# First convolution tap moved from ScalarE to VectorE for later blocks, and a new cross-engine order for the hand-over from block 0 to block 1

A Trainium2 kernel in raw Bass, reviewed for correctness before it was run.

## The reference

~~~python
import jax, jax.numpy as jnp
from jax import lax
import numpy as np
D_MODEL = 1024
BATCH = 1
SEQ = 2048
DEPTH = 1
DEC_BATCH = 1
DEC_SEQ = 64
PAST_LEN = 4096
CHUNK = 64
D_MIX = D_MODEL
ATTN_HEADS = 8
ATTN_KV_HEADS = 2
HEAD_DIM = 64
ATTN_GROUP = ATTN_HEADS // ATTN_KV_HEADS
ATTN_DIM = ATTN_HEADS * HEAD_DIM
KV_DIM = ATTN_KV_HEADS * HEAD_DIM
WINDOW = 128
GLA_HEADS = 4
GLA_DK = 32
GLA_DV = 64
GLA_KDIM = GLA_HEADS * GLA_DK
GLA_VDIM = GLA_HEADS * GLA_DV
GLA_LOWRANK = 16
GLA_TAU = 16.0
CONV_DIM = D_MIX - ATTN_DIM - GLA_VDIM
CONV_WIDTH = 31
NORM_EPS = 1e-6
NEG_INF = -1e30
IN_SPLITS = (ATTN_DIM, KV_DIM, KV_DIM, ATTN_DIM,
             GLA_KDIM, GLA_KDIM, GLA_VDIM, GLA_VDIM, GLA_LOWRANK,
             CONV_DIM, CONV_DIM, CONV_DIM)
IN_COLS = 2832
kernel_name = 'hybrid_streaming_encoder_step'
def rmsnorm(x, g):
    xf = x.astype(jnp.float32)
    xf = xf * lax.rsqrt(jnp.mean(xf * xf, axis=-1, keepdims=True) + NORM_EPS)
    return (xf * g.astype(jnp.float32)).astype(x.dtype)
def layernorm(x, g, b):
    xf = x.astype(jnp.float32)
    mu = jnp.mean(xf, axis=-1, keepdims=True)
    var = jnp.mean(jnp.square(xf - mu), axis=-1, keepdims=True)
    y = (xf - mu) * lax.rsqrt(var + NORM_EPS) * g.astype(jnp.float32) + b.astype(jnp.float32)
    return y.astype(x.dtype)
def alibi_slopes():
    h = jnp.arange(1, ATTN_HEADS + 1, dtype=jnp.float32)
    return jnp.exp2(-8.0 * h / ATTN_HEADS)
def band_attention(q, k_all, v_all, sinks, q_pos0):
    B, L = q.shape[0], q.shape[1]
    C = min(CHUNK, L)
    N = L // C
    band = WINDOW + C
    idx = (jnp.arange(N) * C)[:, None] + jnp.arange(band)[None, :]
    kb = k_all[:, idx].astype(jnp.float32)
    vb = v_all[:, idx].astype(jnp.float32)
    qb = q.astype(jnp.float32).reshape(B, N, C, ATTN_KV_HEADS, ATTN_GROUP, HEAD_DIM)
    q_pos = q_pos0 + jnp.arange(L).reshape(N, C)
    k_pos = q_pos0 - WINDOW + idx
    valid = k_pos >= 0
    s = jnp.einsum('bnqhgd,bnkhd->bnhgqk', qb, kb) * (HEAD_DIM ** -0.5)
    dist = jnp.abs(q_pos[:, :, None] - k_pos[:, None, :]).astype(jnp.float32)
    slopes = alibi_slopes().reshape(ATTN_KV_HEADS, ATTN_GROUP)
    s = s - slopes[None, None, :, :, None, None] * dist[None, :, None, None, :, :]
    s = jnp.where(valid[None, :, None, None, None, :], s, NEG_INF)
    sink = sinks.astype(jnp.float32).reshape(ATTN_KV_HEADS, ATTN_GROUP)[None, None, :, :, None, None]
    m = jnp.maximum(jnp.max(s, axis=-1, keepdims=True), sink)
    p = jnp.exp(s - m)
    w = p / (jnp.sum(p, axis=-1, keepdims=True) + jnp.exp(sink - m))
    o = jnp.einsum('bnhgqk,bnkhd->bnqhgd', w, vb)
    return o.reshape(B, L, ATTN_DIM).astype(q.dtype)
def gla_chunked(q, k, v, log_a, s0):
    B, L, H, _ = q.shape
    DV = v.shape[-1]
    C = min(CHUNK, L)
    N = L // C
    def to_blocks(t):
        return t.astype(jnp.float32).reshape(B, N, C, H, t.shape[-1]).swapaxes(0, 1)
    causal = jnp.tril(jnp.ones((C, C), dtype=bool))
    def step(S, inp):
        qc, kc, vc, gc = inp
        b = jnp.cumsum(gc, axis=1)
        b_last = b[:, -1:]
        q_t = qc * jnp.exp(b)
        k_t = kc * jnp.exp(-b)
        A = jnp.where(causal, jnp.einsum('bthd,bshd->bhts', q_t, k_t), 0.0)
        o = jnp.einsum('bhts,bshv->bthv', A, vc) + jnp.einsum('bthd,bhdv->bthv', q_t, S)
        k_end = kc * jnp.exp(b_last - b)
        S = jnp.exp(b_last[:, 0])[..., None] * S + jnp.einsum('bshd,bshv->bhdv', k_end, vc)
        return S, o
    S, o = lax.scan(step, s0.astype(jnp.float32), (to_blocks(q), to_blocks(k), to_blocks(v), to_blocks(log_a)))
    o = o.swapaxes(0, 1).reshape(B, L, H, DV)
    return o.astype(v.dtype), S
def mixer_layer(x, q_pos0, k_hist, v_hist, gla_s0, conv_hist,
                norm_g, w_in, q_g, k_g, sinks, gla_w_up, gla_b, gla_g,
                conv_w, conv_b, ln_g, ln_b, w_pw, b_pw, w_out):
    B, L, _ = x.shape
    h = rmsnorm(x, norm_g)
    proj = h @ w_in
    offsets = [int(o) for o in np.cumsum(IN_SPLITS)[:-1]]
    aq, ak, av, ag, gq, gk, gv, gg, glr, cv, cgl, cg = jnp.split(proj, offsets, axis=-1)
    q = rmsnorm(aq.reshape(B, L, ATTN_HEADS, HEAD_DIM), q_g)
    k = rmsnorm(ak.reshape(B, L, ATTN_KV_HEADS, HEAD_DIM), k_g)
    v = av.reshape(B, L, ATTN_KV_HEADS, HEAD_DIM)
    k_all = jnp.concatenate([k_hist.astype(k.dtype), k], axis=1)
    v_all = jnp.concatenate([v_hist.astype(v.dtype), v], axis=1)
    y_attn = band_attention(q, k_all, v_all, sinks, q_pos0) * jax.nn.silu(ag)
    new_k = k_all[:, -WINDOW:]
    new_v = v_all[:, -WINDOW:]
    log_a = jax.nn.log_sigmoid((glr @ gla_w_up + gla_b).astype(jnp.float32)) / GLA_TAU
    o, s_fin = gla_chunked(gq.reshape(B, L, GLA_HEADS, GLA_DK) * (GLA_DK ** -0.5),
                           gk.reshape(B, L, GLA_HEADS, GLA_DK),
                           gv.reshape(B, L, GLA_HEADS, GLA_DV),
                           log_a.reshape(B, L, GLA_HEADS, GLA_DK), gla_s0)
    y_gla = rmsnorm(o, gla_g).reshape(B, L, GLA_VDIM) * jax.nn.silu(gg)
    u = cv * jax.nn.sigmoid(cgl)
    u_all = jnp.concatenate([conv_hist.astype(u.dtype), u], axis=1)
    c = lax.conv_general_dilated(u_all, conv_w[:, None, :].astype(u_all.dtype), window_strides=(1,),
                                 padding='VALID', dimension_numbers=('NWC', 'WIO', 'NWC'),
                                 feature_group_count=CONV_DIM) + conv_b
    c = jax.nn.silu(layernorm(c, ln_g, ln_b)) @ w_pw + b_pw
    y_conv = c * jax.nn.silu(cg)
    new_conv = u_all[:, -(CONV_WIDTH - 1):]
    y = jnp.concatenate([y_attn, y_gla.astype(y_attn.dtype), y_conv.astype(y_attn.dtype)], axis=-1) @ w_out
    return x + y.astype(x.dtype), new_k, new_v, s_fin, new_conv
def setup_inputs(seed: int = 0) -> dict:
    key = jax.random.key(seed)
    ks = jax.random.split(key, 24)
    f32 = jnp.float32
    nrm = lambda k, shape, scale: jax.random.normal(k, shape, f32) * scale
    win_rows = min(WINDOW, PAST_LEN)
    return {
        'x_prompt': nrm(ks[0], (BATCH, SEQ, D_MODEL), 1.0),
        'x_sample': nrm(ks[1], (DEC_BATCH, DEC_SEQ, D_MODEL), 1.0),
        'cache_k': nrm(ks[2], (DEPTH, DEC_BATCH, win_rows, ATTN_KV_HEADS, HEAD_DIM), 1.0),
        'cache_v': nrm(ks[3], (DEPTH, DEC_BATCH, win_rows, ATTN_KV_HEADS, HEAD_DIM), 0.5),
        'state_gla': nrm(ks[4], (DEPTH, DEC_BATCH, GLA_HEADS, GLA_DK, GLA_DV), 0.5),
        'state_conv': nrm(ks[5], (DEPTH, DEC_BATCH, CONV_WIDTH - 1, CONV_DIM), 0.5),
        'norm_gain': 1.0 + nrm(ks[6], (DEPTH, D_MODEL), 0.05),
        'w_in': nrm(ks[7], (DEPTH, D_MODEL, IN_COLS), D_MODEL ** -0.5),
        'q_norm_gain': 1.0 + nrm(ks[8], (DEPTH, HEAD_DIM), 0.05),
        'k_norm_gain': 1.0 + nrm(ks[9], (DEPTH, HEAD_DIM), 0.05),
        'attn_sinks': nrm(ks[10], (DEPTH, ATTN_HEADS), 0.5),
        'gla_w_gate_up': nrm(ks[11], (DEPTH, GLA_LOWRANK, GLA_KDIM), GLA_LOWRANK ** -0.5),
        'gla_b_gate': nrm(ks[12], (DEPTH, GLA_KDIM), 0.1),
        'gla_norm_gain': 1.0 + nrm(ks[13], (DEPTH, GLA_DV), 0.05),
        'conv_w': nrm(ks[14], (DEPTH, CONV_WIDTH, CONV_DIM), CONV_WIDTH ** -0.5),
        'conv_b': nrm(ks[15], (DEPTH, CONV_DIM), 0.02),
        'conv_ln_gain': 1.0 + nrm(ks[16], (DEPTH, CONV_DIM), 0.05),
        'conv_ln_bias': nrm(ks[17], (DEPTH, CONV_DIM), 0.02),
        'conv_w_pw': nrm(ks[18], (DEPTH, CONV_DIM, CONV_DIM), CONV_DIM ** -0.5),
        'conv_b_pw': nrm(ks[19], (DEPTH, CONV_DIM), 0.02),
        'w_out': nrm(ks[20], (DEPTH, D_MIX, D_MODEL), D_MIX ** -0.5),
    }
def reference(x_prompt, x_sample, cache_k, cache_v, state_gla, state_conv,
              norm_gain, w_in, q_norm_gain, k_norm_gain, attn_sinks,
              gla_w_gate_up, gla_b_gate, gla_norm_gain,
              conv_w, conv_b, conv_ln_gain, conv_ln_bias, conv_w_pw, conv_b_pw, w_out):
    bp = x_prompt.shape[0]
    zk = jnp.zeros((bp, WINDOW, ATTN_KV_HEADS, HEAD_DIM), x_prompt.dtype)
    zs = jnp.zeros((bp, GLA_HEADS, GLA_DK, GLA_DV), jnp.float32)
    zc = jnp.zeros((bp, CONV_WIDTH - 1, CONV_DIM), x_prompt.dtype)
    yp, ys = x_prompt, x_sample
    pk, pv, ps, pc, sk, sv, ss, sc = [], [], [], [], [], [], [], []
    for l in range(DEPTH):
        params = (norm_gain[l], w_in[l], q_norm_gain[l], k_norm_gain[l], attn_sinks[l],
                  gla_w_gate_up[l], gla_b_gate[l], gla_norm_gain[l],
                  conv_w[l], conv_b[l], conv_ln_gain[l], conv_ln_bias[l], conv_w_pw[l], conv_b_pw[l], w_out[l])
        yp, a, b, c, d = mixer_layer(yp, 0, zk, zk, zs, zc, *params)
        pk.append(a); pv.append(b); ps.append(c); pc.append(d)
        ys, a, b, c, d = mixer_layer(ys, PAST_LEN, cache_k[l], cache_v[l], state_gla[l], state_conv[l], *params)
        sk.append(a); sv.append(b); ss.append(c); sc.append(d)
    return (yp, ys, jnp.stack(pk), jnp.stack(pv), jnp.stack(ps), jnp.stack(pc),
            jnp.stack(sk), jnp.stack(sv), jnp.stack(ss), jnp.stack(sc))
_drawn_inputs = setup_inputs
def setup_inputs(seed=0):
    import zlib
    import numpy as np
    out = dict(_drawn_inputs(seed))
    spreads = {}
    factors = {'q_norm_gain': 23.857,
     'attn_sinks': 57.84,
     'gla_norm_gain': 3.987,
     'conv_b': 8.0,
     'conv_ln_gain': 5.26,
     'conv_ln_bias': 28.061,
     'conv_b_pw': 8.0}
    for name, (base, spread) in spreads.items():
        noise = np.random.default_rng([zlib.crc32(name.encode()), seed]).standard_normal(out[name].shape)
        drawn = base * np.exp(spread * noise) if base else spread * noise
        out[name] = __import__('jax').numpy.asarray(drawn.astype(out[name].dtype))
    for name, factor in factors.items():
        out[name] = (out[name] * factor).astype(out[name].dtype)
    return out
~~~

## The kernel before

This version passed the check below.

Parts that the change does not touch are left out, as marked.

~~~python
from contextlib import ExitStack
import numpy as np
import concourse.bass as bass
from concourse import mybir
ALU = mybir.AluOpType
ACT = mybir.ActivationFunctionType
AX = mybir.AxisListType
F32 = mybir.dt.float32
F32R = mybir.dt.float32r
BF16 = mybir.dt.bfloat16
U16 = mybir.dt.uint16
U32 = mybir.dt.uint32
P = 128
D = 1024
KT = D // P
SEQ = 2048
DEC = 64
CHUNK = 64
TILES = SEQ // P + 1
LAST = TILES - 1
HEADS, KVH, HD = 8, 2, 64
GROUP = HEADS // KVH
GH, GK, GV, LR = 4, 32, 64, 16
CW = 31
HIST = CW - 1
CD = 256
CJ = CD // P
EPS = 1e-6
NEG = -1e30
ATT = HEADS * HD
PAIRS = HEADS // 2
BAND = 3 * CHUNK
AQ, AKV, AG = (0, 512), (512, 256), (768, 512)
GQK, GVC, GGC, GLR = (1280, 256), (1536, 256), (1792, 256), (2048, 16)
CV, CGL, CG = (2064, 256), (2320, 256), (2576, 256)
CHUNKS_A = [[AQ], [AKV], [AG]]
CHUNKS_B = [[CGL, CV], [GLR, GVC], [GGC, CG], [GQK]]
WIDTH_A = [sum(w for _, w in c) for c in CHUNKS_A]
WIDTH_B = [sum(w for _, w in c) for c in CHUNKS_B]
NB = SEQ // 256
WIDE = 256 + DEC
END = NB
CONV = (0, 3, 16, 18, 22, 30, 33, 36, 40, 42, 45, 48)
CONV_END = (0, 4, 24, 28, 34, 48, 52, 56, 62, 62, 62, 62)
U0, U1 = HIST, HIST + 256 + HIST
UB = U1 + DEC
STAGES = 4
STAGE_AT = (0, 512, 1280, 1792)
P_DVE, P_ACT = (0, 1, 2, 4, 6), (3, 5, 7)
INS = ["x_prompt", "x_sample", "cache_k", "cache_v", "state_gla", "state_conv", "norm_gain", "w_in",
       "q_norm_gain", "k_norm_gain", "attn_sinks", "gla_w_gate_up", "gla_b_gate", "gla_norm_gain",
       "conv_w", "conv_b", "conv_ln_gain", "conv_ln_bias", "conv_w_pw", "conv_b_pw", "w_out"]
OUTS = [(1, SEQ, D), (1, DEC, D), (1, 1, P, KVH, HD), (1, 1, P, KVH, HD), (1, 1, GH, GK, GV), (P, CJ, HIST),
        (1, 1, P, KVH, HD), (1, 1, P, KVH, HD), (1, 1, GH, GK, GV), (P, CJ, HIST)]
PARAMS, N_PARAMS = {}, 0
# ... lines 56 to 77 left out
def groups(b):
    if b < 0 or b >= NB:
        return []
    return [(0, 0, 256, (0, 1)), (1, 256, DEC, (2,))] if b == 0 else [(b + 1, 0, 256, (0, 1))]
def groups_before(b):
    return 0 if b <= 0 else b + 1
def tiles(b):
# ... lines 85 to 100 left out
SLOT = slots()
# ... lines 102 to 113 left out
ORDER = banks()
BANK = {s: n % 3 for n, s in enumerate(ORDER)}
# ... lines 116 to 126 left out
W_OUT = KT * sum(WIDTH_B[:3])
W_COLS = W_OUT + 4 * D
def build(nc, ins, consts, x_T, outs):
# ... lines 130 to 132 left out
    xs = nc.dram_tensor("x_normed_scratch", (TILES, P, KT, P), F32, kind="Internal").ap()
    yp, ys, pk_o, pv_o, ps_o, pc_o, sk_o, sv_o, ss_o, sc_o = outs
    es = ExitStack()
    def sb(name, shape, dt=F32, ctx=es):
        return ctx.enter_context(nc.sbuf_tensor(name, shape, dt))
    def sem(name):
        return es.enter_context(nc.semaphore(name))
    with es:
# ... lines 141 to 167 left out
        half = ea.enter_context(nc.sbuf_tensor("half", [P, 832], F32))
# ... lines 169 to 257 left out
        T = [es.enter_context(nc.psum_tensor(f"T{i}", [P, 512], F32)) for i in range(3)]
        J = [es.enter_context(nc.psum_tensor(f"J{i}", [P, 512], F32)) for i in range(3)]
        S = [es.enter_context(nc.psum_tensor(f"S{i}", [P, 512], F32)) for i in range(2)]
# ... lines 261 to 283 left out
        A, B = Pass("a", CHUNKS_A, (0, 1, 2)), Pass("b", CHUNKS_B, (0, 1, 2, 3))
# ... lines 285 to 322 left out
        oT_psum, yg_ready, yg_hi, yg_lo = sem("gla_oT_psum"), sem("gla_y_ready"), sem("gla_y_hi"), sem("gla_y_lo")
        th_ready, u_ready, hist_ready, conv_step = (sem("tanh_ready"), sem("u_ready"), sem("hist_ready"),
                                                   sem("conv_step"))
        gate_raw, gate_mul, gate_done = sem("gate_raw_ready"), sem("gate_multiplied"), sem("gate_ready_b")
        cT_psum, bn_step, ln_mean, ln_r, cn_ready = (sem("cT_psum"), sem("ln_step"), sem("ln_mean"), sem("ln_rinv"),
                                                    sem("conv_normed"))
        cnT_psum, cl_ready, cth_ready, cs_ready = (sem("cnT_psum"), sem("ln_affine_ready"), sem("conv_tanh"),
                                                  sem("conv_silu"))
        pw_psum, yc_ready, yc_hi, yc_lo = sem("pw_psum"), sem("conv_y_ready"), sem("conv_y_hi"), sem("conv_y_lo")
        N_CONSTS_A, N_CONSTS_B = 16 * 5, 2 * 16
# ... lines 333 to 382 left out
                                                   ALU.subtract).then_inc(ps.wlo, 1)
                else:
                    nc.vector.tensor_tensor(lo, src, f(hi), ALU.subtract).then_inc(ps.wlo, 1)
        def x_rows(src_p, src_s, t, cols=slice(0, D)):
            if t.fixed and t.n == LAST:
                return src_s[0, 0:DEC, cols], DEC
            return src_p[0, bass.ds(t.n * P, P), cols], P
        def tokens(t):
            return DEC if t.n == LAST else P
        def taken(t, c):
            return A.taken[c], t.n + (2 if t.n == LAST else 1)
        def chunks_of(t):
            return (0,) if t.n == LAST else (0, 1)
        def own_units(t, units):
            return [u for u in units if u % 2 in chunks_of(t)]
        def y_low_at(at):
            return WIDE + (at + DEC) % WIDE
        def x_slot(ps, t):
            return t.par if ps is A else 1 - t.par
        def load_x_tokens(t):
            need(nc.sync, x_squared, t.n)
            src, rows = x_rows(io["x_prompt"], io["x_sample"], t)
            nc.sync.dma_start(xtok[0:rows, :], src).then_inc(x_token, 16)
            if t.n == LAST:
                nc.sync.dma_start(xtok[DEC:P, :], src).then_inc(x_token, 16)
        def load_x(t):
            need(nc.sync, x_stored[t.par], 16 * t.half)
            src, rows = (xT_s[:, :, :], DEC) if t.n == LAST else (xT_p[t.n], P)
            nc.sync.dma_start(xraw[t.par][:, :, 0:rows], src).then_inc(A.x_loaded[t.par], 16)
        def load_x_half(i):
            ks = half_of_k(i)
# ... lines 414 to 434 left out
        def pair_cols(b, i):
            return slice(i * P, i * P + (DEC if i == 2 else P))
        def split_pair_hi(b, i):
            if b == 0 and i < 2:
                nc.scalar.wait_ge(A.x_loaded[i], 16 * ((TILES + 1 - i) // 2 + 1))
# ... lines 440 to 444 left out
            nc.scalar.activation(xbh[:, :, cols], raw_pair(b)[:, :, cols], ACT.Copy).then_inc(xb_hi, 1)
        def split_pair_lo(b, i):
            nc.vector.wait_ge(xb_hi, tile_no(b, i) + 1)
            cols = pair_cols(b, i)
# ... lines 449 to 871 left out
        def _(act):
            act.wait_ge(first_consts, 16)
            def glu_tanh(b, j):
                n = SLOT["cgl", b, j]
                act.wait_ge(slot_done, n + 1)
                need(act, u_ready, 2 * b + j)
                nc.scalar.activation(th[:, 0:width(b)], bank_of("cgl", b, j)[:, 0:width(b)], ACT.Tanh, scale=0.5).then_inc(
                    th_ready, 1)
            def body_a(t):
# ... lines 881 to 1033 left out
            def take_v(b, i):
# ... lines 1035 to 1041 left out
                nc.scalar.activation(gvt[dst, i, :], bank_of("gv", b, i)[src, LR:LR + 256], ACT.Copy).then_inc(gv_taken, 1)
            def first_tap(b):
                frames = UB - HIST if b == 0 else 256
                act.wait_ge(params_ready, 2 + CJ * b)
                act.wait_ge(u_ready, 2 * b + 2)
                act.wait_ge(hist_ready, b + 1)
                need(act, cT_psum, groups_before(b))
                for j in range(CJ):
                    nc.scalar.activation(acc[:, j, 0:frames], ub[b % 2][:, j, 0:frames], ACT.Identity,
                                         scale=cwh[:, j, 0:1], bias=convp[:, 0, j:j + 1]).then_inc(params_ready, 1)
            def take_gate(b, n):
                at, w = 4 * b + n, width(b)
# ... lines 1054 to 1059 left out
                else:
                    need(act, yc_ready, groups_before(b - 1))
                nc.scalar.activation(graw[n % 2][:, 0:w], bank_of("gg" if n < 2 else "cg", b, n % 2)[:, 0:w], ACT.Copy)
                nc.scalar.activation(dst, bank_of("gg" if n < 2 else "cg", b, n % 2)[:, 0:w], ACT.Tanh, scale=0.5).then_inc(gate_raw, 1)
# ... lines 1064 to 1098 left out
            def conv_silu(g):
# ... lines 1100 to 1103 left out
                act.wait_ge(cnT_psum, gi + 1)
                need(act, yc_lo, groups_before(max(gi - 1, 0)))
                for j in range(CJ):
                    nc.scalar.activation(cl[:, j, off:off + w], bank[:, j * 256:j * 256 + w], ACT.Identity,
                                         scale=convp[:, 1, j:j + 1], bias=convp[:, 2, j:j + 1]).then_inc(cl_ready, 1)
                act.wait_ge(cl_ready, 2 * gi + 2)
                nc.scalar.activation(cth[:, :, off:off + w], cl[:, :, off:off + w], ACT.Tanh, scale=0.5).then_inc(
                    cth_ready, 1)
            def ln_scale(g):
                gi, _, w, own = g
                rows = slice(0, min(w, P))
                bank = T[2] if own == (2,) else S[0]
                act.wait_ge(ln_r, gi + 1)
# ... lines 1117 to 1121 left out
            def y_hi(g, src, dst, scale, ready, done):
                gi, off, w, own = g
                act.wait_ge(ready, gi + 1)
                b = max(gi - 1, 0)
                if b == 0:
                    act.wait_ge(B.wlo, OUT_HI + STAGES if dst is ybg else len(B.pieces))
# ... lines 1128 to 1131 left out
            OUT_HI = 4 * KT
            def first_block():
                take_v(0, 0)
                split_hi(B, 5 * STAGES, 6 * STAGES)
                take_v(0, 1)
                first_tap(0)
                take_v(0, 2)
                act.wait_ge(A.y_lo, 2 * TILES)
                split_hi(B, 3 * KT, 3 * KT + STAGES)
                take_gate(0, 0)
                take_lowrank(0)
                split_hi(B, 3 * KT + STAGES, 4 * KT)
                take_gate(0, 1)
                log_decay(0)
                decays(0)
                take_gate(0, 2)
                take_kend(0)
                act.wait_ge(zeros_b, 6)
                q_blocks(0)
                take_gate(0, 3)
                take_rest(0)
                take_rest(1)
            def take_rest(h):
                act.wait_ge(A.out_psum, 2 * LAST + h + 1)
                nc.scalar.activation(spare(h), bank_of("outa", LAST, h)[DEC:P, :], ACT.Copy).then_inc(o_low, 1)
            def take_rest_b(h):
                act.wait_ge(slot_done, SLOT["out", 0, 4 + h] + 1)
                need(act, v_same, 2 * TILES + 2 + h if h > 0 else 0)
                bank = bank_of("out", 0, 4 + h)
                nc.scalar.activation(on[0:DEC, 2, :], bank[DEC:P, 0:256], ACT.Copy)
                nc.scalar.activation(gvt[0:DEC, 2, :], bank[DEC:P, 256:512], ACT.Copy).then_inc(o_low, 1)
            def second_block(g, sample):
                o_square(g)
                glu_tanh(1, 0)
                o_square(sample)
                glu_tanh(1, 1)
                act.wait_ge(A.out_psum, 2 * TILES)
                split_hi(B, OUT_HI, OUT_HI + STAGES)
                take_v(1, 0)
                y_hi(g, on_y(g), ybg, 4.0, yg_ready, yg_hi)
                take_v(1, 1)
                y_hi(sample, on_y(sample), ybg, 4.0, yg_ready, yg_hi)
                split_hi(B, OUT_HI + 4, OUT_HI + 6)
                take_gate(1, 0)
                take_lowrank(1)
                take_gate(1, 1)
                log_decay(1)
                ln_scale(g)
                ln_scale(sample)
                first_tap(1)
                take_gate(1, 2)
                conv_silu(g)
                conv_silu(sample)
                split_hi(B, OUT_HI + 6, OUT_HI + 8)
                take_gate(1, 3)
                decays(1)
                for c in (g, sample):
                    y_hi(c, cl[:, :, c[1]:c[1] + c[2]], ybc, 0.25, yc_ready, yc_hi)
                take_kend(1)
                q_blocks(1)
            for b in range(NB + 1):
                cur, done = b < NB, groups(b - 1) if b < NB else []
                if b < 2:
                    first_block() if b == 0 else second_block(done[0], done[1])
                    split_pair_hi(b + 1, 0)
                    split_pair_hi(b + 1, 1)
                    continue
                if not cur:
                    break
                o_square(done[0])
                if b == 2:
                    take_rest_b(0)
                    take_rest_b(1)
                glu_tanh(b, 0)
                glu_tanh(b, 1)
                y_hi(done[0], on_y(done[0]), ybg, 4.0, yg_ready, yg_hi)
                take_v(b, 0)
                first_tap(b)
                take_v(b, 1)
                ln_scale(done[0])
                take_gate(b, 0)
                take_lowrank(b)
                conv_silu(done[0])
                take_gate(b, 1)
                log_decay(b)
                take_gate(b, 2)
                decays(b)
                take_gate(b, 3)
                y_hi(done[0], cl[:, :, 0:256], ybc, 0.25, yc_ready, yc_hi)
                take_kend(b)
                q_blocks(b)
                if b == NB - 1:
                    g = groups(b)[0]
# ... lines 1225 to 1228 left out
                if b + 1 < NB:
                    split_pair_hi(b + 1, 0)
                    split_pair_hi(b + 1, 1)
        @block.vector
        def _(dve):
# ... lines 1234 to 1238 left out
            heads = lambda b: b.rearrange("p (h d) -> p h d", d=HD)
            def glu(b, j):
                n = SLOT["cv", b, j]
                dve.wait_ge(slot_done, n + 1)
# ... lines 1243 to 1246 left out
                nc.vector.scalar_tensor_tensor(ub[b % 2][:, j, U0:U0 + 256], th[:, 0:256], 1.0, bank_of("cv", b, j)[:, 0:256],
                                               ALU.add, ALU.mult).then_inc(u_ready, 1)
            def y_lo_half(t, g):
                dve.wait_ge(A.y_hi, 2 * t.n + g + 1)
# ... lines 1251 to 1284 left out
            def body_a(t):
                t1, t2 = t + 1, t + 2
                def scores_max(n):
                    for c in chunks_of(t):
                        u = 2 * n + c
                        cols = slice((2 - c) * CHUNK if t.n == 0 else 0, BAND)
                        nc.vector.tensor_tensor_reduce(
                            out=unit(u)[:, cols], in0=S[n % 2][:, c * BAND:(c + 1) * BAND][:, cols],
                            in1=bias[:, n, cols], scale=1.0, scalar=sinks[:, n:n + 1],
                            op0=ALU.add, op1=ALU.max, accum_out=mx[:, u:u + 1]).then_inc(s_max, 1)
                def scores_neg(n):
                    nc.vector.tensor_scalar(nmx[:, 2 * n:2 * n + 2], mx[:, 2 * n:2 * n + 2], -1.0, None,
# ... lines 1297 to 1355 left out
                if t.real():
                    if t.n == LAST:
                        glu(0, 0)
                    dve.wait_ge(s_psum, 4 * t.n + 3)
                    scores_max(2)
# ... lines 1361 to 1388 left out
                if t.n == LAST:
                    glu(0, 1)
                def pT_lo(g):
                    dve.wait_ge(pt_hi, 4 * t.n + 1 + g * (1 + len(chunks_of(t))))
# ... lines 1393 to 1430 left out
                if t.n == LAST - 1:
                    split_pair_lo(0, 0)
                elif t.real():
                    y_lo_half(t, 0)
                    y_half(t, 1)
                if t.n == LAST:
                    split_lo(B, 4 * STAGES, 5 * STAGES)
            over_tiles(dve, body_a)
            def history(b):
                if b == 0:
                    nc.vector.memset(ub[0][:, :, 0:HIST], 0.0)
                    nc.vector.tensor_scalar(ub[0][:, :, U1 - HIST:U1], uh[:, :, :], 2.0, None, ALU.mult).then_inc(
                        hist_ready, 1)
                else:
                    nc.vector.tensor_copy(ub[b % 2][:, :, 0:HIST], ub[(b - 1) % 2][:, :, 256:U0 + 256]).then_inc(
                        hist_ready, 1)
            def conv(b, a, e):
                frames = UB - HIST if b == 0 else 256
                for n in range(max(a, CJ), e):
                    tap, j = n // CJ, n % CJ
                    src = ub[b % 2][:, j, tap:tap + frames]
                    w = cwh[:, j, tap:tap + 1]
                    if tap == 1:
                        dve.wait_ge(params_ready, 2 + CJ * b + j + 1)
                    else:
                        dve.wait_ge(conv_step, CJ * (CW - 1) * b + n - CJ - 1)
                    nc.vector.scalar_tensor_tensor(acc[:, j, 0:frames], src, w, acc[:, j, 0:frames], ALU.mult,
                                                   ALU.add).then_inc(conv_step, 1)
            def u_out(b):
                i, at = (0, 256) if b == NB - 1 else (1, UB - HIST)
                dve.wait_ge(u_ready, 2 * b + 2)
                nc.vector.tensor_scalar(ust[:, i, :, :], ub[b % 2][:, :, at:at + HIST], 0.5, None, ALU.mult).then_inc(
                    u_copied, 1)
            def o_sums(g):
                gi, _, w, own = g
                rows = slice(0, min(w, P))
                dve.wait_ge(go_sq, gi + 1)
                nc.vector.tensor_reduce(oss[rows, own[0] * GH:own[-1] * GH + GH],
                                        on[rows, own[0]:own[-1] + 1, :].rearrange("p i (h d) -> p (i h) d", d=GV), AX.X,
                                        ALU.add).then_inc(go_ss, 1)
            def o_norm(g):
                gi, _, w, own = g
                rows = slice(0, min(w, P))
                n = len(own) * GH
                bank = T[0] if own == (2,) else S[1]
# ... lines 1476 to 1481 left out
            def y_gla(g):
                gi, off, w, own = g
                b = max(gi - 1, 0)
                dve.wait_ge(oT_psum, gi + 1)
                dve.wait_ge(gate_done, 4 * b + 2)
# ... lines 1487 to 1495 left out
            def ln_stats(g):
                gi, _, w, own = g
                rows = slice(0, min(w, P))
                dve.wait_ge(cT_psum, gi + 1)
                for n, i in enumerate(own):
                    last = nc.vector.bn_stats(bst[rows, i, :], (T[2] if own == (2,) else S[0])[rows, 256 * n:256 * n + 256])
# ... lines 1502 to 1506 left out
            def ln_scale_end(g):
                gi, _, w, own = g
                rows = slice(0, min(w, P))
                bank = T[2] if own == (2,) else S[0]
                dve.wait_ge(ln_r, gi + 1)
# ... lines 1512 to 1521 left out
            def y_conv(g):
                gi, off, w, own = g
                b = max(gi - 1, 0)
                dve.wait_ge(pw_psum, gi + 1)
                dve.wait_ge(gate_done, 4 * b + 4)
# ... lines 1527 to 1531 left out
            def logit_parts(b):
                w = width(b)
                dve.wait_ge(z_psum, b + 1)
                nc.vector.tensor_scalar(zm[:, 0:w], T[1][:, 0:w], 0.0, 0.0625, ALU.min, ALU.mult).then_inc(z_parts, 1)
                dve.wait_ge(z_parts, 2 * b + 1)
                nc.vector.scalar_tensor_tensor(ez[:, 0:w], zm[:, 0:w], 32.0, T[1][:, 0:w], ALU.mult,
# ... lines 1538 to 1617 left out
            OUT_LO = 4 * KT
            def first_block():
                history(0)
                u_out(0)
                conv(0, 0, 3)
                split_lo(B, 3 * KT, 3 * KT + STAGES)
                conv(0, 3, 6)
                split_lo(B, 3 * KT + STAGES, 4 * KT)
                logit_parts(0)
                conv(0, 6, 11)
                decay_sums(0)
                conv(0, 11, 15)
                k_scaled(0)
                conv(0, 15, 18)
                q_scaled(0)
                conv(0, 18, 22)
                q_full(0)
                dve.wait_ge(zeros_b, 6)
                conv(0, 22, 24)
                mask_scores(0, 0)
                mask_scores(0, 1)
                conv(0, 24, 30)
                state(0, 0)
                split_pair_lo(1, 0)
                add_out(A, Tile(0, LAST), 0, bank_of("outa", LAST, 0))
                conv(0, 30, 32)
                state(0, 1)
                mask_scores(0, 2)
                split_pair_lo(1, 1)
                add_out(A, Tile(0, LAST), 1, bank_of("outa", LAST, 1))
            def second_block(g, sample):
                conv(0, 32, 36)
                o_sums(g)
                conv(0, 36, 41)
                o_norm(g)
                history(1)
                glu(1, 0)
                state(0, 2)
                conv(0, 41, 45)
                o_sums(sample)
                conv(0, 45, 49)
                o_norm(sample)
                conv(0, 49, 51)
                glu(1, 1)
                split_lo(B, OUT_LO, OUT_LO + STAGES)
                y_gla(g)
                conv(0, 51, 57)
                y_gla(sample)
                y_lo(g, on_y(g), ybg, 4.0, yg_hi, yg_lo)
                conv(0, 57, 2 * CW)
                split_lo(B, OUT_LO + 4, OUT_LO + 6)
                logit_parts(1)
                ln_stats(g)
                ln_stats(sample)
                y_lo(sample, on_y(sample), ybg, 4.0, yg_hi, yg_lo)
                decay_sums(1)
                conv(1, 0, 6)
                conv_gate(g)
                conv_gate(sample)
                split_lo(B, OUT_LO + 6, OUT_LO + 8)
                y_conv(g)
                k_scaled(1)
# ... lines 1680 to 1682 left out
                y_lo(sample, cl[:, :, 256:WIDE], ybc, 0.25, yc_hi, yc_lo)
                conv(1, 6, 17)
                q_full(1)
                conv(1, 17, 21)
                add(0, 0, 0)
                conv(1, 21, 25)
                add(0, 0, 1)
                mask_scores(1, 0)
                mask_scores(1, 1)
            for b in range(NB + 1):
                p = b - 1
                cur, prev, done = b < NB, b > 0, groups(b - 1) if b < NB else []
                if b < 2:
                    first_block() if b == 0 else second_block(done[0], done[1])
                    if b == 0:
                        continue
                at = CONV_END if b == NB - 1 else CONV
                taps = lambda n: conv(b, at[n], at[n + 1])
                if 1 < b < NB:
                    g = done[0]
                    o_sums(g)
                    conv(p, 48, 52)
                    o_norm(g)
                    history(b)
                    glu(b, 0)
                    conv(p, 52, 2 * CW)
                    ln_stats(g)
                    glu(b, 1)
                    if b == NB - 1:
                        u_out(b)
# ... lines 1713 to 1752 left out
                elif b < NB:
                    split_pair_lo(b + 1, 0)
                    add(p, 1, 0)
                    split_pair_lo(b + 1, 1)
                    to = (40, 42, 45, 48) if b > 1 else (25, 28, 33, 37)
                    conv(b, to[0], to[1])
# ... lines 1759 to 1773 left out
        def _(pe):
            def project_b(kind, b, j):
                w = width(b)
                c, at = {"cgl": (0, 0), "cv": (0, 256), "gg": (2, 0), "cg": (2, 256), "gq": (3, 0), "gk": (3, P)}[kind]
# ... lines 1778 to 1798 left out
            def body_a(t):
# ... lines 1800 to 1831 left out
                if t.real():
                    pe.wait_ge(rb_taken, min(t.n + 2, TILES))
                    if t.n == LAST:
                        pe.wait_ge(*taken(t, 2))
# ... lines 1836 to 1841 left out
                if t1.real() and t.n > 1:
                    project(A, t1, 0, bank_of("in", t1.n, 0), 1)
                def scores(n):
                    if n < 2:
                        need(pe, o_sum, 4 * t.n)
# ... lines 1847 to 1941 left out
            def output_b(b, i, h):
                high, low = i * P, y_low_at(i * P)
                bank = empty_bank("out", b, 2 * i + h)
                if h == 0 and (i == 0 or i == 2):
                    pe.wait_ge(yg_lo, groups_before(b + 1) if b > 0 else 1 + i // 2)
                    pe.wait_ge(yc_lo, groups_before(b + 1) if b > 0 else 1 + i // 2)
                for k in range(4):
                    hi, lo = weights(W_OUT + k * D + h * 512, 512)
# ... lines 1950 to 1955 left out
            def output_end(b):
                o_T(groups(b)[0])
                pe.wait_ge(yc_lo, groups_before(b + 1))
                for s in (0, 1):
                    output_half(empty_bank("out", b, s), s // 2, s % 2, (2, 3))
                pe.wait_ge(yg_lo, groups_before(b + 1))
                for s in (0, 1):
                    output_half(bank_of("out", b, s), s // 2, s % 2, (0, 1)).then_inc(slot_done, 1)
# ... lines 1964 to 1975 left out
            def o_T(g):
                gi, off, w, own = g
                bank = T[1 if gi == END else 2]
                pe.wait_ge(go_n, gi + 1)
                need(pe, yg_ready, gi)
                if gi == END:
                    pe.wait_ge(g_state, TILES)
                    pe.wait_ge(cn_ready, gi + 1)
                rows = min(w, P)
                for n, i in enumerate(own):
                    for j in range(CJ):
                        last = nc.tensor.transpose(bank[:, j * 256 + n * P:j * 256 + n * P + rows],
                                                   on[0:rows, i, j * P:(j + 1) * P], ident[0:rows, 0:rows])
                last.then_inc(oT_psum, 1)
            def conv_T(g):
                gi, off, w, own = g
                b = max(gi - 1, 0)
                pe.wait_ge(conv_step, CJ * (CW - 1) * (b + 1))
                bank = T[2] if own == (2,) else S[0]
                if own == (2,):
                    pe.wait_ge(yg_ready, gi + 1)
                if gi == END:
                    pe.wait_ge(a_masked, TILES)
                rows = min(w, P)
                for n, i in enumerate(own):
                    for j in range(CJ):
                        at = U1 - U0 if i == 2 else i * P
                        last = nc.tensor.transpose(bank[0:rows, n * 256 + j * P:n * 256 + (j + 1) * P],
                                                   acc[:, j, at:at + rows], ident[:, :])
                last.then_inc(cT_psum, 1)
            def cn_T(g):
                gi, off, w, own = g
                bank = T[0] if own == (2,) or gi == END else S[1]
                pe.wait_ge(cn_ready, gi + 1)
                if gi == END:
                    pe.wait_ge(ke_taken, NB)
                rows = min(w, P)
                for n, i in enumerate(own):
                    for j in range(CJ):
# ... lines 2015 to 2017 left out
            def pointwise(g):
                gi, off, w, own = g
                pe.wait_ge(cs_ready, gi + 1)
                pe.wait_ge(yg_ready, gi if gi == END else groups_before(max(gi - 1, 0) + 1))
                need(pe, yc_ready, gi)
                pe.wait_ge(cn_ready, groups_before(max(gi - 1, 0) + 1))
                if gi == END:
                    pe.wait_ge(a_masked, TILES)
# ... lines 2026 to 2046 left out
            def kend_T(b):
                pe.wait_ge(kend_ready, b + 1)
                need(pe, cl_ready, 2 * groups_before(b))
                for i in range(2):
                    last = nc.tensor.transpose(T[0][:, i * P:(i + 1) * P], kb[:, i, 3:5, :].rearrange("p c n -> p (c n)"),
# ... lines 2052 to 2054 left out
                last.then_inc(kT_psum, 1)
            def scores(b, i):
                bank = S[0] if i == 1 else T[2]
                by_head = lambda ap: ap.rearrange("p (h n) -> p h n", n=CHUNK)
                pe.wait_ge(qbd_ready, b + 1)
                if i == 0:
                    need(pe, yc_ready, groups_before(b))
                elif i == 1:
                    need(pe, cn_ready, groups_before(b))
                else:
                    pe.wait_ge(a_masked, 1)
# ... lines 2066 to 2072 left out
                last.then_inc(a_psum, 1)
            def state_update(b, own):
                pe.wait_ge(ke_taken, b + 1)
                if own == (2,):
                    pe.wait_ge(g_state, 2)
                for i in own:
                    rows = slice(0, DEC if i == 2 else P)
                    nc.tensor.matmul(T[1][:, 256 * (i % 2):256 * (i % 2) + 256], ke[rows, i, :], gvt[rows, i, :],
                                     start=True, stop=True).then_inc(su_psum, 1)
            def gla_o(b, i):
                n = tile_no(b, i)
                rows = DEC if i == 2 else P
# ... lines 2085 to 2087 left out
                if i == 0:
                    need(pe, cl_ready, 2 * groups_before(b))
                if i < 2:
                    need(pe, g_state, n)
# ... lines 2092 to 2098 left out
            def first_block():
                for i in tiles(0):
                    project_v(0, i)
                project_b("gg", 0, 0)
                lowrank_T(0)
                project_b("gg", 0, 1)
                gate_logits(0)
                project_b("cg", 0, 0)
                project_b("gk", 0, 0)
                project_b("gq", 0, 0)
                kend_T(0)
                project_b("cg", 0, 1)
                scores(0, 0)
                scores(0, 1)
                output(A, Tile(0, LAST), 0, empty_bank("outa", LAST, 0))
                state_update(0, (0, 1))
                gla_o(0, 0)
                output(A, Tile(0, LAST), 1, empty_bank("outa", LAST, 1))
                gla_o(0, 1)
                scores(0, 2)
            def second_block_start(g, sample):
                project_v(1, 0)
                o_T(g)
                project_v(1, 1)
                o_T(sample)
                project_b("gg", 1, 0)
                lowrank_T(1)
                project_b("gg", 1, 1)
                gate_logits(1)
                conv_T(g)
                conv_T(sample)
                project_b("cg", 1, 0)
                cn_T(g)
                cn_T(sample)
                project_b("cg", 1, 1)
            for b in range(NB + 1):
                p = b - 1
                done = groups(b - 1) if b < NB else []
                if b == NB:
                    output_end(p)
                    break
                if b == 0:
                    first_block()
                    continue
                project_b("cgl", b, 0)
                if b == 1:
                    state_update(0, (2,))
                project_b("cv", b, 0)
                if b == 1:
                    gla_o(0, 2)
                project_b("cgl", b, 1)
                project_b("cv", b, 1)
                if b == 1:
                    second_block_start(done[0], done[1])
                else:
                    conv_T(done[0])
                    o_T(done[0])
                    project_v(b, 0)
                    project_v(b, 1)
                    project_b("gg", b, 0)
                    lowrank_T(b)
                    cn_T(done[0])
                    project_b("gg", b, 1)
                    gate_logits(b)
                    project_b("cg", b, 0)
                    pointwise(done[0])
                    project_b("cg", b, 1)
                project_b("gk", b, 0)
                if b == 1:
                    pointwise(done[0])
                project_b("gq", b, 0)
                if b == 1:
                    pointwise(done[1])
                output_b(p, 0, 0)
                kend_T(b)
                output_b(p, 0, 1)
                scores(b, 0)
                scores(b, 1)
                output_b(p, 1, 0)
                if b == NB - 1:
                    conv_T(groups(b)[0])
                state_update(b, (0, 1))
                gla_o(b, 0)
                output_b(p, 1, 1)
                if b == NB - 1:
                    cn_T(groups(b)[0])
                gla_o(b, 1)
                if b == NB - 1:
                    pointwise(groups(b)[0])
# ... lines 2188 to 2204 left out
def packed_params(inputs, reset, mask):
# ... lines 2206 to 2210 left out
    wup[0:LR], wup[LR] = inputs["gla_w_gate_up"][0], inputs["gla_b_gate"][0]
    convp = np.stack([by_channel(inputs[n][0]) for n in ("conv_b", "conv_ln_gain", "conv_ln_bias")], 1)
    out = {"reset": np.ascontiguousarray(reset, np.uint8).view(np.float32), "mask": np.ascontiguousarray(mask, np.uint8).view(np.float32),
           "wpw": np.moveaxis(np.asarray(inputs["conv_w_pw"][0]).reshape(CJ, P, CD), 0, 1),
           "convw": np.moveaxis(by_channel(inputs["conv_w"][0]), 1, 2), "convp": convp,
           "uh": np.moveaxis(by_channel(inputs["state_conv"][0, 0]), 1, 2),
           "glagain": np.tile(inputs["gla_norm_gain"][0], P // GV),
           "bpw": by_channel(inputs["conv_b_pw"][0]), "wup": wup, "sts": sts}
    return np.concatenate([np.asarray(out[n]).reshape(P, w) for n, (_, w, _) in PARAMS.items()], 1)
def kernel(**inputs):
# ... lines 2221 to 2224 left out
    for name in INS:
        a = np.ascontiguousarray(inputs[name])
        arrays[f"in_{name}"] = a
        ins.append(nc.dram_tensor(f"in_{name}", a.shape, mybir.dt.from_np(a.dtype), kind="ExternalInput").ap())
    bias, ident, reset, mask = shape_constants()
    for n, a in enumerate((bias, ident, packed_params(inputs, reset, mask))):
        a = np.ascontiguousarray(a)
        arrays[f"const_{n}"] = a
        consts.append(nc.dram_tensor(f"const_{n}", a.shape, mybir.dt.from_np(a.dtype), kind="ExternalInput").ap())
    x_T = []
    for n, (a, tok) in enumerate(((inputs["x_prompt"], P), (inputs["x_sample"], DEC))):
# ... lines 2236 to 2238 left out
        x_T.append(nc.dram_tensor(f"xT_{n}", a.shape, mybir.dt.from_np(a.dtype), kind="ExternalInput").ap())
    outs = [nc.dram_tensor(f"out_{n}", shape, F32, kind="ExternalOutput").ap() for n, shape in enumerate(OUTS)]
# ... lines 2241 to 2247 left out
~~~

## The change

ScalarE is relieved of the first depthwise-convolution tap from block 2 onwards. VectorE now computes it as one multiply-add with the bias, and a helper `conv_steps(b)` counts 60 steps for each of blocks 0 and 1 and 62 for every later one. Around the start of block 1, the next token pair is split earlier, so that TensorE can begin `project_b("cgl", 1, 0)` before the remaining linear-attention work of block 0. The GLU, output-norm and state steps are re-interleaved to fill the waits between engines.

~~~diff
--- before.py
+++ after.py
@@ -394,8 +394,10 @@
         def chunks_of(t):
             return (0,) if t.n == LAST else (0, 1)
         def own_units(t, units):
             return [u for u in units if u % 2 in chunks_of(t)]
+        def conv_steps(b):
+            return CJ * (CW * b - min(b, 2))
         def y_low_at(at):
             return WIDE + (at + DEC) % WIDE
         def x_slot(ps, t):
             return t.par if ps is A else 1 - t.par
@@ -1148,8 +1150,10 @@
                 take_kend(0)
                 act.wait_ge(zeros_b, 6)
                 q_blocks(0)
                 take_gate(0, 3)
+                split_pair_hi(1, 0)
+                split_pair_hi(1, 1)
                 take_rest(0)
                 take_rest(1)
             def take_rest(h):
                 act.wait_ge(A.out_psum, 2 * LAST + h + 1)
@@ -1162,10 +1166,10 @@
                 nc.scalar.activation(gvt[0:DEC, 2, :], bank[DEC:P, 256:512], ACT.Copy).then_inc(o_low, 1)
             def second_block(g, sample):
                 o_square(g)
                 glu_tanh(1, 0)
+                glu_tanh(1, 1)
                 o_square(sample)
-                glu_tanh(1, 1)
                 act.wait_ge(A.out_psum, 2 * TILES)
                 split_hi(B, OUT_HI, OUT_HI + STAGES)
                 take_v(1, 0)
                 y_hi(g, on_y(g), ybg, 4.0, yg_ready, yg_hi)
@@ -1192,10 +1196,11 @@
             for b in range(NB + 1):
                 cur, done = b < NB, groups(b - 1) if b < NB else []
                 if b < 2:
                     first_block() if b == 0 else second_block(done[0], done[1])
-                    split_pair_hi(b + 1, 0)
-                    split_pair_hi(b + 1, 1)
+                    if b == 1:
+                        split_pair_hi(2, 0)
+                        split_pair_hi(2, 1)
                     continue
                 if not cur:
                     break
                 o_square(done[0])
@@ -1205,9 +1210,8 @@
                 glu_tanh(b, 0)
                 glu_tanh(b, 1)
                 y_hi(done[0], on_y(done[0]), ybg, 4.0, yg_ready, yg_hi)
                 take_v(b, 0)
-                first_tap(b)
                 take_v(b, 1)
                 ln_scale(done[0])
                 take_gate(b, 0)
                 take_lowrank(b)
@@ -1445,16 +1449,26 @@
                     nc.vector.tensor_copy(ub[b % 2][:, :, 0:HIST], ub[(b - 1) % 2][:, :, 256:U0 + 256]).then_inc(
                         hist_ready, 1)
             def conv(b, a, e):
                 frames = UB - HIST if b == 0 else 256
-                for n in range(max(a, CJ), e):
+                base = conv_steps(b)
+                by_act = CJ if b < 2 else 0
+                for n in range(max(a, by_act), e):
                     tap, j = n // CJ, n % CJ
                     src = ub[b % 2][:, j, tap:tap + frames]
                     w = cwh[:, j, tap:tap + 1]
-                    if tap == 1:
+                    if tap == 0:
+                        if j == 0:
+                            dve.wait_ge(u_ready, 2 * b + 2)
+                            dve.wait_ge(hist_ready, b + 1)
+                            dve.wait_ge(cT_psum, groups_before(b))
+                        nc.vector.tensor_scalar(acc[:, j, 0:frames], src, w, convp[:, 0, j:j + 1], ALU.mult,
+                                                ALU.add).then_inc(conv_step, 1)
+                        continue
+                    if tap == 1 and b < 2:
                         dve.wait_ge(params_ready, 2 + CJ * b + j + 1)
                     else:
-                        dve.wait_ge(conv_step, CJ * (CW - 1) * b + n - CJ - 1)
+                        dve.wait_ge(conv_step, base + n - by_act - 1)
                     nc.vector.scalar_tensor_tensor(acc[:, j, 0:frames], src, w, acc[:, j, 0:frames], ALU.mult,
                                                    ALU.add).then_inc(conv_step, 1)
             def u_out(b):
                 i, at = (0, 256) if b == NB - 1 else (1, UB - HIST)
@@ -1635,34 +1649,36 @@
                 dve.wait_ge(zeros_b, 6)
                 conv(0, 22, 24)
                 mask_scores(0, 0)
                 mask_scores(0, 1)
-                conv(0, 24, 30)
+                conv(0, 24, 27)
+                split_pair_lo(1, 0)
+                split_pair_lo(1, 1)
                 state(0, 0)
-                split_pair_lo(1, 0)
+                conv(0, 27, 30)
                 add_out(A, Tile(0, LAST), 0, bank_of("outa", LAST, 0))
                 conv(0, 30, 32)
                 state(0, 1)
                 mask_scores(0, 2)
-                split_pair_lo(1, 1)
                 add_out(A, Tile(0, LAST), 1, bank_of("outa", LAST, 1))
             def second_block(g, sample):
                 conv(0, 32, 36)
                 o_sums(g)
                 conv(0, 36, 41)
                 o_norm(g)
                 history(1)
                 glu(1, 0)
+                conv(0, 41, 45)
                 state(0, 2)
-                conv(0, 41, 45)
+                conv(0, 45, 48)
                 o_sums(sample)
-                conv(0, 45, 49)
+                conv(0, 48, 50)
+                glu(1, 1)
+                conv(0, 50, 53)
                 o_norm(sample)
-                conv(0, 49, 51)
-                glu(1, 1)
                 split_lo(B, OUT_LO, OUT_LO + STAGES)
                 y_gla(g)
-                conv(0, 51, 57)
+                conv(0, 53, 57)
                 y_gla(sample)
                 y_lo(g, on_y(g), ybg, 4.0, yg_hi, yg_lo)
                 conv(0, 57, 2 * CW)
                 split_lo(B, OUT_LO + 4, OUT_LO + 6)
@@ -1989,9 +2005,9 @@
                 last.then_inc(oT_psum, 1)
             def conv_T(g):
                 gi, off, w, own = g
                 b = max(gi - 1, 0)
-                pe.wait_ge(conv_step, CJ * (CW - 1) * (b + 1))
+                pe.wait_ge(conv_step, conv_steps(b + 1))
                 bank = T[2] if own == (2,) else S[0]
                 if own == (2,):
                     pe.wait_ge(yg_ready, gi + 1)
                 if gi == END:
@@ -2113,10 +2129,8 @@
                 output(A, Tile(0, LAST), 0, empty_bank("outa", LAST, 0))
                 state_update(0, (0, 1))
                 gla_o(0, 0)
                 output(A, Tile(0, LAST), 1, empty_bank("outa", LAST, 1))
-                gla_o(0, 1)
-                scores(0, 2)
             def second_block_start(g, sample):
                 project_v(1, 0)
                 o_T(g)
                 project_v(1, 1)
@@ -2141,13 +2155,16 @@
                     first_block()
                     continue
                 project_b("cgl", b, 0)
                 if b == 1:
-                    state_update(0, (2,))
+                    gla_o(0, 1)
+                    scores(0, 2)
                 project_b("cv", b, 0)
                 if b == 1:
+                    state_update(0, (2,))
+                project_b("cgl", b, 1)
+                if b == 1:
                     gla_o(0, 2)
-                project_b("cgl", b, 1)
                 project_b("cv", b, 1)
                 if b == 1:
                     second_block_start(done[0], done[1])
                 else:
~~~

## The check

The check is the build for the chip, then a run in the instruction-level simulator with its race detector on. The run must end, and the outputs must be finite and agree with the reference within bounds. The ways it can end:

A. it passes
B. a data race: two accesses to the same memory (SBUF, PSUM or DRAM) that nothing orders, a PSUM bank conflict among them
C. a semaphore race: a wait that different increments can meet, or an increment or clear that is not ordered with a wait and can change what the wait sees
D. deadlock or hang: instructions wait on each other for ever, whether the build finds the cycle, the simulator stops, or the run times out
E. NaN or inf turns up in an output or on the way
F. wrong values: finite, but they differ from the reference by more than the check allows
G. a read of memory that was never written or still holds another tile's data, or an access out of bounds
H. the build refuses the kernel: no space, an operand or instruction that the hardware rules do not allow, or a check of the builder such as low-precision accumulation
I. the chip stops the program with an error

## The review, before the run

**Step counts of `conv_step`.** `CJ * (CW * b - min(b, 2))` gives 0, 60, 120, 182 and so on, and 492 at b = 8. VectorE emits n = 2..61 for blocks 0 and 1 (60 each) and n = 0..61 for blocks 2 to 7 (62 each). That is 120 + 372 = 492, which matches the `conv_T` wait for `END`. Inside a block, step n needs step n-2.
- For b < 2 the wait is `base + n - 3`, the same as before.
- For b >= 2 it is `base + n - 1`, which counts steps 0..n-2. At b = 2, n = 2 it waits for 121, which tap 0 with j = 0 supplies.

The cut points of block 0 stay contiguous: 24-27-30-32-36-41-45-48-50-53-57-62.

**`params_ready`.** ScalarE's taps take it from 2 to 4 and then 6. VectorE waits for 3, 4, 5 and 6 in blocks 0 and 1 only. No visible wait needs a later value. `cwh` and `convp` were ordered before VectorE by those waits.

**`acc` and `ub`.** Tap 0 on VectorE waits for `u_ready`, `hist_ready` and `cT_psum >= groups_before(b)`. The last covers TensorE's reads of `acc` for the previous block. The j = 1 tap follows in the same queue.
- It cannot hang. `ln_stats(g)` has already waited for the same `cT_psum` count. The old tap 1 depended on ScalarE's tap, which needed `u_ready` 2b+2, so the call must come after `glu(b, 1)`.
- ScalarE no longer waits there for `u_ready` 2b+2, which `glu(b, 1)` raises. Its next operations are `take_v(b, 1)`, ordered by `slot_done`, and `ln_scale`, ordered by `ln_r`. `take_gate(b, 0)` is ordered after `glu(b, 1)` too, because its bank was freed by `u_ready`.

**`xbh` and `xbl`, written earlier.** `split_pair_hi(1, ·)` now follows `take_gate(0, 3)`. That gate reads `cg(0, 1)`, TensorE's last projection of block 0, so all reads of the old pair are finished. VectorE's low half follows through `xb_hi`.

**J banks.** The order of slots is unchanged: `cg(0,1)`, `outa 0`, `outa 1`, `cgl(1,0)`, `cv(1,0)`, `cgl(1,1)`, `cv(1,1)`. With three banks:
- `cgl(1,0)` needs only `take_gate(0, 3)`.
- `cv(1,0)` needs `add_out(0)`.
- `cgl(1,1)` needs `add_out(1)`.
- `cv(1,1)` needs `glu_tanh(1, 0)`.

**Deadlock walk.**
- VectorE finishes both `split_pair_lo(1, ·)` before `state(0, 0)`, so `cgl(1,0)` can run.
- `gla_o(0, 1)` then needs `state(0, 0)`, which needs `state_update(0, (0, 1))`, earlier on TensorE.
- `mask_scores(0, 2)` needs `scores(0, 2)`, now after `cgl(1,0)`; nothing in that chain needs `add_out(1)`.
- `glu_tanh(1, 1)` needs `u_ready` 3. `glu(1, 0)` supplies it from `cv(1,0)` and, of ScalarE's steps in `second_block`, depends only on `o_square(g)` and `glu_tanh(1, 0)`.
- `o_square(sample)` then waits for `gla_o(0, 2)`, behind `cgl(1,1)`, whose bank is free by then.
- If `state(0, 2)` waits for `gla_o(0, 2)`, that still resolves.

**T and S banks.** `scores(0, 2)` reuses T[2] behind `a_masked` 1. `state_update(0, (2,))` reuses T[1] behind `g_state` 2. `o_T(sample)` still waits for `go_n` 2 before later T[0] use. The increments of `a_psum`, `su_psum`, `go_sq` and `g_state` keep their order.

**Operands and numerics.** `tensor_scalar` takes two [P, 1] scalars. The Trainium skill's VectorE page requires them to share a dtype, and both appear to be fp32. The result differs from the ScalarE form only in rounding.

**Least trusted place.** The end of block 0 on VectorE. Formerly `split_pair_lo(1, 0)` implied that both `take_rest` calls and `gla_o(0, 0)` were done. Now `state(0, 1)` must rely on its own waits, in lines not shown. The general loop needs the same state ordering, so those waits very probably exist. The queue position of the pair-1 load is also hidden. The old order already needed that pair's first tile split before `add_out(0)`.

Chances: A 84%, B 6%, C 2%, D 5%, E 0.5%, F 1%, G 0.5%, H 0.5%, I 0.5%.

Forecast: A.

## The result

The version passed the check.

## An earlier try

An earlier version of this change deadlocked:

~~~text
DeadlockException: Deadlock detected!
simulate(): machine quiescent with 48 timeline(s) still parked — deadlock:
  core 0 I-10342: parked on DeviceAcquire { device: Engine { engine: PE, component: WAIT_STAGE }, role: OTHER, parts: DeviceParts { mask: 65535, mode: 0 } }
  core 0 I-10342: parked on SemWait { wait: SyncWait { sync_type: semaphore, id: 152, ant_name: Some("x_pair_lo"), wait_mode: sem_ge_imm, wait_value: Some(5), wait_reg: None }, receive_overhead_ns: 29 }
  core 0 I-10343: parked on DeviceAcquire { device: Engine { engine: PE, component: WAIT_STAGE }, role: OTHER, parts: DeviceParts { mask: 65535, mode: 0 } }
  core 0 I-10344: parked on DeviceAcquire { device: Engine { engine: PE, component: WAIT_STAGE }, role: OTHER, parts: DeviceParts { mask: 65535, mode: 0 } }
  core 0 I-10345: parked on DeviceAcquire { device: Engine { engine: PE, component: WAIT_STAGE }, role: OTHER, parts: DeviceParts { mask: 65535, mode: 0 } }
  core 0 I-10346: parked on DeviceAcquire { device: Engine { engine: PE, component: WAIT_STAGE }, role: OTHER, parts: DeviceParts { mask: 65535, mode: 0 } }
[cut]
~~~

From that version to this one:

~~~diff
--- before.py
+++ after.py
@@ -1646,44 +1646,44 @@
                 q_scaled(0)
                 conv(0, 18, 22)
                 q_full(0)
                 dve.wait_ge(zeros_b, 6)
                 conv(0, 22, 24)
                 mask_scores(0, 0)
                 mask_scores(0, 1)
                 conv(0, 24, 27)
                 split_pair_lo(1, 0)
+                split_pair_lo(1, 1)
                 state(0, 0)
                 conv(0, 27, 30)
                 add_out(A, Tile(0, LAST), 0, bank_of("outa", LAST, 0))
                 conv(0, 30, 32)
                 state(0, 1)
                 mask_scores(0, 2)
-                split_pair_lo(1, 1)
                 add_out(A, Tile(0, LAST), 1, bank_of("outa", LAST, 1))
             def second_block(g, sample):
                 conv(0, 32, 36)
                 o_sums(g)
                 conv(0, 36, 41)
                 o_norm(g)
                 history(1)
                 glu(1, 0)
                 conv(0, 41, 45)
                 state(0, 2)
                 conv(0, 45, 48)
                 o_sums(sample)
                 conv(0, 48, 50)
                 glu(1, 1)
                 conv(0, 50, 53)
                 o_norm(sample)
                 split_lo(B, OUT_LO, OUT_LO + STAGES)
                 y_gla(g)
-                conv(0, 51, 57)
+                conv(0, 53, 57)
                 y_gla(sample)
                 y_lo(g, on_y(g), ybg, 4.0, yg_hi, yg_lo)
                 conv(0, 57, 2 * CW)
                 split_lo(B, OUT_LO + 4, OUT_LO + 6)
                 logit_parts(1)
                 ln_stats(g)
                 ln_stats(sample)
                 y_lo(sample, on_y(sample), ybg, 4.0, yg_hi, yg_lo)
                 decay_sums(1)
~~~

## Which parts matter

Each of these was run through the same check:

- the change without its part at lines 1453 to 1641 (from `if tap == 1:`) of the kernel before: deadlocked ("DeadlockException: Deadlock detected! / simulate(): machine quiescent with 48 timeline(s) still parked — deadlock: /   core 0 I-10330: parked on DeviceAcquire { device: Engine { engine: PE, component: WAIT_STAGE }, role: OTHER, parts: DeviceParts { mask: 65535, mode: 0 } }")
- the change without its part at lines 1993 to 2149 (from `pe.wait_ge(conv_step, CJ * (CW - 1) * (b + 1))`) of the kernel before: failed with a data race ("RaceCondition: Single-core race (core 0) / READ(acc) without proper synchronization with prior op WRITE(acc) which is DVE instruction #1337, but this READ is only synchronized with DVE instructions through #1336. / Prior Instruction I-5520 : DVE TensorScalarPtr wait:S[conv_step]>=179 out=[dt.float32@acc_set:[[700, 128], [1, 256]]] in=[dt.float32@ub0_set+30:[[760, 128], [1, 256]], dt.float32@cwh_set+30:[[62, 128], [1, 1]], dt.float32@acc_set:[[700, 128], [1, 256]]] op0=AluOpType.mult reverse0=False op1=AluOpType.add reverse1=False apply_transpose=False is")

## Why

**Pair split against the first projection of block 1.** Code order comes first.
- TensorE runs `project_b("cgl", 1, 0)` before `gla_o(0, 1)` and `scores(0, 2)`.
- VectorE runs `split_pair_lo(1, 0)`, `split_pair_lo(1, 1)`, `state(0, 0)`, and only later `mask_scores(0, 2)`.

The projection needs the low halves of the whole pair, and both now stand ahead of anything that needs TensorE to pass it.

In the earlier try, `split_pair_lo(1, 1)` stood after `mask_scores(0, 2)`. TensorE parked on `x_pair_lo` with `wait_value: Some(5)`. Three low splits of block 0 and two of block 1 make five, so the fifth is `split_pair_lo(1, 1)`. VectorE had to get through `mask_scores(0, 2)` first, which needs `scores(0, 2)`, queued on TensorE behind the parked projection. That closes the cycle. The increment of `x_pair_lo`, the wait on it in `project_b` and the wait in `mask_scores` are in lines left out, so all three are inferred from the message and the order.

**Step counts.** Blocks 0 and 1 give 60 increments of `conv_step`, later ones 62. `conv_steps(b + 1)` is 60, 120, 182 and so on to 492.

The second left-out run restores the old TensorE parts, including `CJ * (CW - 1) * (b + 1)`. Its race names a write with `S[conv_step]>=179`, `ub0_set+30` and `cwh_set+30`. In block 2 the wait is `base + n - by_act - 1` = 120 + 60 - 0 - 1 = 179, so this is n = 60: tap 30, j = 0. The old wait of 180 covers only n = 0..59, which fits "only synchronized with DVE instructions through #1336" against #1337. The new wait of 182 covers both last steps.

That run also used TensorE's old order around block 1 and reported nothing earlier, so up to that point the TensorE reorder does not look needed against deadlocks or races; the run ended before outputs were compared.

**First tap on VectorE.** It waits for `u_ready`, `hist_ready` and `cT_psum`, which order it after the GLU output, the history copy and TensorE's reads of `acc`. The first two are VectorE's own increments and look redundant. The Trainium skill's page "VectorE: DVE Perf Modes" says that queue order does not make a same-engine read-after-write safe.

For b >= 2, tap 1 must stop waiting on `params_ready`. ScalarE now leaves it at 6, while the old wait `2 + CJ * b + j + 1` would ask for 7 at b = 2.

**The first left-out run.** Counted from the hunk headers, it drops the tap-0 code and the inserted splits. The removal of the old `split_pair_lo(1, 1)` lies past line 1641 and would stay. So it holds two causes: a missing fifth split at block 1, and the wait for 7 at block 2. The missing split comes first in code order. The printed line names no semaphore, so the run does not separate them.

**Cut points.** The passing version goes `conv(0, 50, 53)` then `conv(0, 53, 57)`. The earlier try had `conv(0, 51, 57)`, which repeats n = 51 and 52. That adds two steps (tap 25 with j = 1, tap 26 with j = 0) twice and raises `conv_step` by two, so later waits would be met early. Its effect alone is not run; the deadlock came first.

**ScalarE order.** `glu_tanh(1, 1)` needs `u_ready` 3. `glu(1, 0)` supplies it ahead of `o_sums(sample)`, so moving the tanh before `o_square(sample)` closes no cycle.

**Not settled.** The waits inside `state`, `add_out`, `take_gate` and `split_pair_hi`, and the bank order, are wholly or partly in lines left out. The pass shows that they suffice in this check, not which of them carries the order.

## On a chip

No chip run is shown, and neither is any gain in speed. The Trainium skill's page "ScalarE: Activation LUTs" gives scale and bias there as one multiply-add with a single rounding. How the chip's VectorE rounds its multiply and add for the moved tap rests on nothing shown.

## The review in hindsight

The forecast was right. Two steps decided it. The first was "VectorE finishes both `split_pair_lo(1, ·)` before `state(0, 0)`, so `cgl(1,0)` can run"; the earlier try deadlocked with one of those splits placed later. The second was the count 60, 120, 182 up to 492; the second left-out run raced exactly where the old 180 falls short of 182.

The check of the cut points, 24-27-30-32-36-41-45-48-50-53-57-62, also covered the overlap that the earlier try contained.

One point was right but incomplete. For `params_ready` the review said that no visible wait needs a later value, but it did not say that the old tap-1 wait would have asked for 7 in block 2. The condition `tap == 1 and b < 2` therefore appears there as a fact, not as a guard the change depends on.

The place it trusted least, a possible missing wait at the end of block 0, raised no fault in the passing run. The fault that the earlier try had there was a cycle, not a race.

## What to carry to other kernels

When work on one in-order engine is moved ahead of other work, list what the moved item waits for. Check that every producer of it stands, on its own engine, before anything that needs the work it overtook. When a step moves to another engine and takes its increment along, recompute every absolute wait on both semaphores, the one that gained increments and the one that lost them. Where a sequence is cut into ranges, check that each range starts where the last one ended.
